# A change to a kernel

A Trainium2 kernel in raw Bass. Each change is traced through the code before it is run; then its result is given, and at the end why.

## The inputs

From the reference program:

~~~python
D_MODEL = 1024
BATCH = 1
SEQ = 256
DEPTH = 2
GRID_W = 64
NA_HEAD_DIM = 64
NA_HEADS = (D_MODEL // 2) // NA_HEAD_DIM
NA_WIN_H_MAX = 8
NA_WIN_W = 16
NA_QBLOCK_W = 16
NA_KBLOCK_W = NA_QBLOCK_W + NA_WIN_W
ML_HEADS = 4
ML_HEAD_DIM = (D_MODEL // 2) // ML_HEADS
ML_CHUNK = 64
D_A = NA_HEADS * NA_HEAD_DIM
D_B = ML_HEADS * ML_HEAD_DIM
D_MIX = D_A + D_B
AB_IN = 3 * D_A + 4 * D_B + 4 * ML_HEADS
CONV_W = 3
D_FF = ((8 * D_MODEL // 3 + 255) // 256) * 256
N_EVEN = (DEPTH + 1) // 2
N_ODD = DEPTH // 2
DEEPNORM_ALPHA = (2 * DEPTH) ** 0.25
DEEPNORM_BETA = (8 * DEPTH) ** -0.25
LN_EPS = 1e-5
kernel_name = "hybrid_natten_mlstm_shortconv_macaron"
_drawn_inputs = setup_inputs
def setup_inputs(seed: int = 0) -> dict:
    key = jax.random.key(seed)
    ks = jax.random.split(key, 16)
    nrm = jax.random.normal
    x = nrm(ks[0], (BATCH, SEQ, D_MODEL), jnp.float32)
    ln_g = 1.0 + 0.02 * nrm(ks[1], (DEPTH, 3, D_MODEL), jnp.float32)
    ln_b = 0.02 * nrm(ks[2], (DEPTH, 3, D_MODEL), jnp.float32)
    ffn_w_in = nrm(ks[3], (DEPTH, 2, D_MODEL, 2 * D_FF), jnp.float32) * D_MODEL ** -0.5
    ffn_w_out = nrm(ks[4], (DEPTH, 2, D_FF, D_MODEL), jnp.float32) * (D_FF ** -0.5 * DEEPNORM_BETA)
    ab_w_in = nrm(ks[5], (N_EVEN, D_MODEL, AB_IN), jnp.float32) * D_MODEL ** -0.5
    f_bias = jnp.linspace(3.0, 6.0, ML_HEADS, dtype=jnp.float32)
    zero_h = jnp.zeros((ML_HEADS,), jnp.float32)
    ab_gate_b = jnp.stack([zero_h, f_bias, zero_h, f_bias])[None] + 0.1 * nrm(ks[6], (N_EVEN, 4, ML_HEADS), jnp.float32)
    na_rpb = 0.02 * nrm(ks[7], (N_EVEN, NA_HEADS, 2 * NA_WIN_H_MAX - 1, 2 * NA_WIN_W - 1), jnp.float32)
    ml_gn_g = 1.0 + 0.02 * nrm(ks[8], (N_EVEN, D_B), jnp.float32)
    ab_w_out = nrm(ks[9], (N_EVEN, D_MIX, D_MODEL), jnp.float32) * (D_MIX ** -0.5 * DEEPNORM_BETA)
    sc_w_in = nrm(ks[10], (N_ODD, D_MODEL, 3 * D_MODEL), jnp.float32) * D_MODEL ** -0.5
    sc_conv_w = nrm(ks[11], (N_ODD, CONV_W, D_MODEL), jnp.float32) * CONV_W ** -0.5
    sc_conv_b = 0.02 * nrm(ks[12], (N_ODD, D_MODEL), jnp.float32)
    sc_w_out = nrm(ks[13], (N_ODD, D_MODEL, D_MODEL), jnp.float32) * (D_MODEL ** -0.5 * DEEPNORM_BETA)
    return {"x": x, "ln_g": ln_g, "ln_b": ln_b, "ffn_w_in": ffn_w_in, "ffn_w_out": ffn_w_out,
            "ab_w_in": ab_w_in, "ab_gate_b": ab_gate_b, "na_rpb": na_rpb, "ml_gn_g": ml_gn_g,
            "ab_w_out": ab_w_out, "sc_w_in": sc_w_in, "sc_conv_w": sc_conv_w,
            "sc_conv_b": sc_conv_b, "sc_w_out": sc_w_out}
def setup_inputs(seed=0):
    import zlib
    import numpy as np
    out = dict(_drawn_inputs(seed))
    spreads = {}
    factors = {'na_rpb': 8.0, 'ml_gn_g': 8.0, 'sc_conv_b': 8.0}
    for name, (base, spread) in spreads.items():
        noise = np.random.default_rng([zlib.crc32(name.encode()), seed]).standard_normal(out[name].shape)
        drawn = base * np.exp(spread * noise) if base else spread * noise
        out[name] = __import__('jax').numpy.asarray(drawn.astype(out[name].dtype))
    for name, factor in factors.items():
        out[name] = (out[name] * factor).astype(out[name].dtype)
    return out
~~~

## The kernel

This version passes the check below. Parts that the changes do not touch are left out, as marked.

~~~python
from contextlib import ExitStack
import numpy as np
import concourse.bass as bass
from concourse import mybir
ALU = mybir.AluOpType
ACT = mybir.ActivationFunctionType
F32 = mybir.dt.float32
F32R = mybir.dt.float32r
P = 128
D = 1024
S = 256
NT = S // P
KB = D // P
# ... lines 14 to 18 left out
ML_H, ML_D = 4, 128
# ... lines 20 to 22 left out
N_GATES = 4 * ML_H
# ... lines 24 to 26 left out
RING = 4
TILES = 4
LEAD = 3
FILL = 16
FFN, MIX, CONV = "ffn", "mix", "conv"
MIX_COLS = ["va", "qa", "ka", "qb", "kb", "vb", "ob"]
MIX_AT = {n: i for i, n in enumerate(["qa", "ka", "va", "qb", "kb", "vb", "ob"])}
TRANSPOSED = ("qb", "kb", "qa", "ka")
PHASES = [(FFN, FSTEPS, FKB), (MIX, len(MIX_COLS), KB), (FFN, FSTEPS, FKB),
          (FFN, FSTEPS, FKB), (CONV, 3 * D // 512, KB), (FFN, FSTEPS, FKB)]
CONV_STEPS = [(1, 0), (2, 0), (0, 0), (1, 1), (2, 1), (0, 1)]
USED = []
GROUP0, STEP0, BATCH0 = [], [], []
_g = _n = 0
_m = 4
for _kind, _steps, _kb in PHASES:
    GROUP0.append(_g)
    STEP0.append(_n)
    BATCH0.append(_m)
    _g += 2 * _steps + _kb // 2
    _n += _steps
    for _i in range(_steps):
# ... lines 49 to 55 stand in the diff
def x_batch(phase):
# ... lines 57 to 63 stand in the diff
def ml_bank(h):
    return 5 if h % 2 else 7
def splits_after(i, q):
    late = 3 if MIX_COLS[i] in TRANSPOSED else 2
    return [2 * i + LEAD] * (q == 0) + [2 * i + 1 + LEAD] * (q == late)
def constants():
# ... lines 70 to 77 left out
    cols.append(np.where((kc >= start) & (kc < start + WIN_W), 0, NEG)[:, ::-1])
# ... lines 79 to 86 left out
def build(nc, x, ln_g, ln_b, ab_gate_b, na_rpb, ml_gn_g, weights, gate_w, conv_taps, consts, out):
    ctx = ExitStack()
    with ctx:
        def sem(name):
            return ctx.enter_context(nc.semaphore(name))
        def sb(name, shape, dt=F32):
            return ctx.enter_context(nc.sbuf_tensor(name, shape, dt))
        raw = sb("raw", [P, RING, TILES * 512])
        w_hi = sb("w_hi", [P, RING, TILES * 512], F32R)
        w_lo = sb("w_lo", [P, RING, TILES * 512], F32R)
        xs = sb("xs", [P, NT, D])
        ax = sb("ax", [P, NT, D])
        xT_hi = sb("xT_hi", [P, KB, S], F32R)
        xT_lo = sb("xT_lo", [P, KB, S], F32R)
        gb = sb("gb", [P, 2, D])
        cst = sb("cst", [P, CONST_W])
# ... lines 103 to 109 stand in the diff
        rstd = sb("rstd", [P, 8])
        minus_half = sb("minus_half", [P, 8])
        small = sb("small", [P, 16, 16])
        ident = cst[:, 0:P]
        tri_f = cst[:, P:2 * P]
# ... lines 115 to 120 left out
        arena_at = -(-nc.sbuf_base // 32) * 32
        sb("arena", [P, ARENA // 4])
        at = {}
        def place(phase, name, shape, dt=F32):
            size = int(np.prod(shape[1:])) * 4
            offset = at.get(phase, 0)
            at[phase] = offset + size
            assert at[phase] <= ARENA, (phase, name, at[phase])
            return nc.alloc_sbuf_tensor_at(name, shape, dt, offset=arena_at + offset)
        hT_hi = place(FFN, "hT_hi", [P, FKB, S], F32R)
        hT_lo = place(FFN, "hT_lo", [P, FKB, S], F32R)
        hid = place(FFN, "hid", [P, 2, NT, 256])
        score = place(MIX, "score", [P, ML_H, 3 * S])
        yaT_hi = place(MIX, "yaT_hi", [P, 4, S], F32R)
        yaT_lo = place(MIX, "yaT_lo", [P, 4, S], F32R)
        q_ml = place(MIX, "q_ml", [P, 4, S])
        k_ml = place(MIX, "k_ml", [P, 4, S])
        ybT_hi = nc.alloc_sbuf_tensor_at("ybT_hi", [P, 4, S], F32R, offset=arena_at + at[MIX] - 8192)
        ybT_lo = nc.alloc_sbuf_tensor_at("ybT_lo", [P, 4, S], F32R, offset=arena_at + at[MIX] - 4096)
        q_na, k_na = (gb[:, j, :].rearrange("p (b n) -> p b n", b=4) for j in range(2))
        v_ml = place(MIX, "v_ml", [P, NT, 512])
        o_gate = place(MIX, "o_gate", [P, NT, 512])
# ... lines 143 to 148 stand in the diff
        h_ml = xs[:, :, 0:512]
        na_s = xs[:, :, 512:1024]
        cgT = place(CONV, "cgT", [P, 4, S])
        uT = place(CONV, "uT", [P, 4, S + 2])
        yT = place(CONV, "yT", [P, 4, S])
        zT = place(CONV, "zT", [P, 4, S])
        zT_hi = place(CONV, "zT_hi", [P, KB, S], F32R)
        zT_lo = place(CONV, "zT_lo", [P, KB, S], F32R)
        taps = sb("taps", [P, KB, 4])
        psum = ctx.enter_context(nc.psum_tensor("psum", [P, 8, 512], F32))
        def pair(p):
            return psum[:, 2 * p:2 * p + 2, :]
        raw_in = [sem(f"raw_in{i}") for i in range(RING)]
        hi_made = sem("hi_made")
        lo_made = sem("lo_made")
        group_used = sem("group_used")
        proj_ready = sem("proj_ready")
# ... lines 166 to 171 left out
        tp_lo = sem("tp_lo")
        acc_ready = sem("acc_ready")
# ... lines 174 to 177 left out
        v_step = sem("v_step")
        p_step = sem("p_step")
        x_in = [sem(f"x_in{t}") for t in range(NT)]
        ident_in = sem("ident_in")
        cst_in = sem("cst_in")
        gb_in = sem("gb_in")
        wg_in = sem("wg_in")
        wg_split = sem("wg_split")
# ... lines 186 to 191 stand in the diff
        row_ready = sem("row_ready")
        ml_s_ready = sem("ml_s_ready")
        ml_free = sem("ml_free")
        max_ready = sem("max_ready")
        ml_w_ready = sem("ml_w_ready")
# ... lines 197 to 222 left out
        def wait_batch_bank(e, m):
            if m >= 2:
                e.wait_ge(tp_lo, m - 1)
        @block.sync
        def _(sp):
            sp.dma_start(xs[:, 0, :], x[0, 0:P, :]).then_inc(x_in[0], 16)
            def fill(g, slot):
                if not isinstance(g, int) or g >= RING:
                    sp.wait_ge(lo_made, g - RING + 1)
                sp.dma_start(raw[:, slot, :], weights[bass.ds(g * P, P), :]).then_inc(raw_in[slot], FILL)
            fill(0, 0)
            fill(1, 1)
            sp.dma_start(xs[:, 1, :], x[0, P:S, :]).then_inc(x_in[1], 16)
            fill(2, 2)
            fill(3, 3)
            with sp.Fori(1, GROUPS // RING) as it:
                for slot in range(RING):
                    fill(it * RING + slot, slot)
            for g in range(GROUPS // RING * RING, GROUPS):
                fill(g, g % RING)
            for t in range(NT):
                for c in range(2):
                    sp.wait_ge(x_ready, 4 * LAST + 2 * t + c + 1)
                    sp.dma_start(out[0, t * P:(t + 1) * P, c * 512:(c + 1) * 512],
                                 xs[:, t, c * 512:(c + 1) * 512]).then_inc(out_done, 16)
            sp.wait_ge(out_done, 16 * 4)
        @block.gpsimd
        def _(pool):
            nc.gpsimd.memset(minus_half[:, :], -0.5).then_inc(p_step, 1)
            pool.wait_ge(lo_made, 4)
# ... lines 253 to 259 stand in the diff
            def rsqrt(n):
                nonlocal done
                done += 1
                pool.wait_ge(var_ready, done)
                nc.gpsimd.tensor_tensor(rstd[:, 0:n], var_eps[:, 0:n], minus_half[:, 0:n],
                                        ALU.pow).then_inc(rstd_ready, 1)
            for phase, (kind, _, _) in enumerate(PHASES):
                if phase:
                    pool.wait_ge(x_ready, 4 * phase)
                def norm_rows():
                    layer, i = divmod(phase, 3)
                    for j, v in enumerate((ln_g, ln_b)):
                        pool.dma_start(gb[:, j, :], v[layer, i, :].partition_broadcast(P)).then_inc(gb_in, 16)
# ... lines 273 to 279 stand in the diff
                            pool.dma_start(rpb[64 * r2:64 * r2 + 64, :, j, :],
                                           bass.AP(na_rpb.tensor, first,
                                                   [[1, 64], [RPB_R * RPB_C, NA_H], [1, GRID_W]])
                                           ).then_inc(rpb_in, 16)
                    pool.dma_start(gn_gain[:, :], ml_gn_g[0].partition_broadcast(P)).then_inc(gn_in, 16)
# ... lines 285 to 287 left out
                    nc.gpsimd.tensor_tensor(v, v, mask_na.unsqueeze(1).to_broadcast([P, NA_H * 6, GRID_W]),
                                            ALU.add).then_inc(rpb_made, 1)
# ... lines 290 to 292 left out
                for t in range(NT):
                    rsqrt(1)
        @block.tensor
        def _(pe):
            mm = nc.tensor.matmul
            def split_mm(ps, s_hi, s_lo, m_hi, m_lo, first, last):
                mm(ps, s_hi, m_hi, start=first, stop=False)
                mm(ps, s_hi, m_lo, start=False, stop=False)
                return mm(ps, s_lo, m_hi, start=False, stop=last)
            def tile(slot, i):
                return w_hi[:, slot, i * 512:(i + 1) * 512], w_lo[:, slot, i * 512:(i + 1) * 512]
# ... lines 304 to 307 left out
            def x_transposes(phase, t):
                for c in range(2):
                    m = x_batch(phase) + 2 * t + c
                    if phase == 0:
                        pe.wait_ge(x_in[t], 16)
                        pe.wait_ge(ident_in, 16)
                    else:
                        pe.wait_ge(x_ready, 4 * (phase - 1) + 2 * t + c + 1)
                    wait_batch_bank(pe, m)
                    transposes(m, [xs[:, t, (4 * c + k) * P:(4 * c + k + 1) * P] for k in range(4)])
            def natural_step(par, slots, g, after=None, new_x=None):
                for t in range(NT):
                    for c in range(2):
                        if t == 0:
                            pe.wait_ge(lo_made, g + 1 + c)
                        if new_x is not None:
                            pe.wait_ge(tp_hi, x_batch(new_x) + 2 * t + c + 1)
                        tok = slice(t * P, (t + 1) * P)
                        ps = pair(par)[:, t, :]
                        for i in range(4):
                            hi, lo = tile(slots[c], i)
                            mm(ps, xT_hi[:, 4 * c + i, tok], hi, start=(c, i) == (0, 0), stop=False)
                            mm(ps, xT_hi[:, 4 * c + i, tok], lo, start=False, stop=False)
                        if new_x is not None:
                            pe.wait_ge(tp_lo, x_batch(new_x) + 2 * t + c + 1)
                        for i in range(4):
                            hi, _ = tile(slots[c], i)
                            last = mm(ps, xT_lo[:, 4 * c + i, tok], hi, start=False, stop=(c, i) == (1, 3))
                        if (t, c) == (1, 0):
                            last.then_inc(group_used, 1)
                        if (t, c) == (0, 1):
                            last.then_inc(proj_ready, 1)
# ... lines 340 to 359 stand in the diff
                        last.then_inc(proj_ready, 1)
# ... lines 361 to 419 stand in the diff
                def hid_transposes(par, h_count, m_wait, bank):
                    pe.wait_ge(hid_ready, h_count)
                    pe.wait_ge(tp_lo, m_wait)
                    for i in range(4):
                        kk, t = divmod(i, 2)
                        last = nc.tensor.transpose(psum[:, 4 + bank, i * P:(i + 1) * P],
                                                   hid[:, par, t, kk * P:(kk + 1) * P], ident)
                    last.then_inc(tp_ready, 1)
                def step(s, off=0):
                    par = (n0 + off) % 2
                    g = s * 2 + (g0 + 2 * off)
                    slots = [(g0 + 2 * off) % RING, (g0 + 2 * off + 1) % RING]
# ... lines 432 to 441 left out
                    natural_step(par, slots, g, after, phase if first else None).then_inc(proj_ready, 1)
# ... lines 443 to 454 left out
                output(phase, lambda kb: hT_hi[:, kb, :], lambda kb: hT_lo[:, kb, :],
                       lambda: pe.wait_ge(hid_ready, h0 + FSTEPS - 1), lambda j: pe.wait_ge(tp_lo, lo0 + j), last_transposes)
            def mix(phase):
                g0, n0, m0 = GROUP0[phase], STEP0[phase], BATCH0[phase]
                def step(i):
                    if i >= 2:
                        pe.wait_ge(proj_saved, i - 1)
                    slots = [(g0 + 2 * i) % RING, (g0 + 2 * i + 1) % RING]
                    f = transposed_step if MIX_COLS[i] in TRANSPOSED else natural_step
                    f((n0 + i) % 2, slots, g0 + 2 * i, lambda q: small_work(i, q),
                      None if i else phase).then_inc(proj_ready, 1)
                    small_work(i, 3)
# ... lines 467 to 483 stand in the diff
                    mm(cum[:, 1, 0, :], tri_f, lf[:, 1, 0, :], start=False, stop=True)
                    mm(cum[:, 1, 1, :], tri_b, lf[:, 1, 1, :], start=True, stop=True)
                    mm(cum[:, 0, 1, :], ones, lf[:, 1, 1, :], start=True, stop=False)
                    mm(cum[:, 0, 1, :], tri_b, lf[:, 0, 1, :], start=False, stop=True).then_inc(cum_ready, 1)
                def rows_of(h):
                    r = small[:, 1, :].rearrange("p (t d h) -> p t d h", t=2, d=2)
                    pe.wait_ge(gate_v, 3)
                    if h:
                        pe.wait_ge(ml_free, h)
                    for d in range(2):
                        for t in range(NT):
                            c = (2 * d + t) * P
                            last = mm(psum[:, 7, c:c + P], r[:, t, d, h:h + 1].to_broadcast([P, P]), ident,
# ... lines 497 to 541 left out
                def na_scores(h):
                    blk, po = h // 2, 64 * (h % 2)
# ... lines 544 to 560 left out
                def na_pv(h):
                    blk, po = h // 2, 64 * (h % 2)
                    pe.wait_ge(na_t_saved, h + 1)
                    if h % 2 == 0 and h:
                        pe.wait_ge(ya_lo, blk)
                    for kh in range(2):
                        last = mm(psum[po:po + 64, 6, 0:S], v_na[:, kh, h * NA_D:(h + 1) * NA_D],
# ... lines 568 to 576 left out
                def small_work(i, q):
                    at = 4 * i + q
                    if at == 1:
                        x_transposes(phase, 1)
# ... lines 581 to 586 stand in the diff
                    if 0 <= at - NA_QUARTER < NA_H + 3:
                        na_slot(at - NA_QUARTER)
                    if at in QK_QUARTERS:
                        qk(QK_QUARTERS.index(at))
                    if at == ML_QUARTER:
# ... lines 592 to 596 left out
                x_transposes(phase, 0)
                for i in range(len(MIX_COLS)):
                    step(i)
                def wait_blocks(j):
                    if j == 0:
                        pe.wait_ge(ml_h_saved, ML_H)
                    if j == 2:
                        output_T(0)
                        output_T(1)
                    if j >= 2:
                        pe.wait_ge(yb_lo, j - 1)
                output(phase, lambda kb: (yaT_hi if kb < 4 else ybT_hi)[:, kb % 4, :],
                       lambda kb: (yaT_lo if kb < 4 else ybT_lo)[:, kb % 4, :],
                       lambda: pe.wait_ge(proj_saved, 7), wait_blocks)
# ... lines 611 to 625 stand in the diff
            for phase, (kind, _, _) in enumerate(PHASES):
                {FFN: ffn, MIX: mix, CONV: conv}[kind](phase)
        @block.scalar
        def _(act):
            copy = nc.scalar.copy
            act.dma_start(ident, consts[:, 0:P]).then_inc(ident_in, 16)
            counts = {"group": group_used, "proj": proj_ready, "acc": acc_ready}
            def split_hi(g, later=0):
                if g >= GROUPS:
                    return
                slot = g % RING
                act.wait_ge(raw_in[slot], later * FILL + (g // RING + 1) * FILL)
                if g >= RING:
                    which, value = USED[g - RING]
                    act.wait_ge(counts[which], later * {"group": 2, "proj": 4, "acc": 0}[which] + value)
                copy(w_hi[:, slot, :], raw[:, slot, :]).then_inc(hi_made, 1)
# ... lines 642 to 644 left out
            def x_in_phase(phase):
# ... lines 646 to 659 left out
                nc.scalar.mul(ax[:, :, :], xs[:, :, :], ALPHA).then_inc(ax_ready, 1)
            def ffn(phase):
                g0, n0, m0 = GROUP0[phase], STEP0[phase], BATCH0[phase]
                h0 = sum(k == FFN for k, _, _ in PHASES[:phase]) * FSTEPS
                lo0 = m0
                def evacuate(s, off):
                    par = (n0 + off) % 2
                    act.wait_ge(proj_ready, s * 2 + (2 * (n0 + off) + 2))
# ... lines 668 to 694 left out
                if phase == 0:
                    act.wait_ge(wg_in, 32)
                    copy(wg_hi[:, :, :], wg[:, :, :]).then_inc(wg_split, 1)
                for j in range(1, FKB // 2 - 1):
                    split_hi(g1 + j + LEAD)
            def mix(phase):
                g0, n0, m0 = GROUP0[phase], STEP0[phase], BATCH0[phase]
                dest = {"vb": v_ml[:, :, :], "ob": o_gate[:, :, :], "va": v_na[:, :, :], "qb": q_ml[:, :, :],
                        "kb": k_ml[:, :, :], "qa": q_na, "ka": k_na}
                def evacuate(i):
                    name = MIX_COLS[i]
                    act.wait_ge(proj_ready, 2 * (n0 + i) + 2)
# ... lines 707 to 719 left out
                def ml_exp(h):
                    act.wait_ge(max_ready, 1)
                    for d in range(2):
                        for t in range(NT):
                            lo, hi = region(d, t)
# ... lines 725 to 751 left out
                def save_na_T(h):
# ... lines 753 to 755 left out
                    copy(p_na[:, h % 2, :, :], psum[:, 4, :].rearrange("p (a n) -> p a n", a=2)
                         ).then_inc(na_t_saved, 1)
                def out_hi(blk):
                    act.wait_ge(na_o_ready, 2 * blk + 2)
                    copy(yaT_hi[:, blk, :], psum[:, 6, 0:S]).then_inc(ya_hi, 1)
                def na_slot(k):
                    if 0 <= k - 2 < NA_H:
                        save_na_T(k - 2)
                    if k < NA_H:
                        na_exp_of(k)
                    if k >= 4 and k % 2 == 0:
# ... lines 767 to 782 stand in the diff
                            ml_exp((16, 17, 20, 21).index(4 * i + q))
                        if 4 * i + q == 22:
                            act.wait_ge(gate_v, 4)
                            nc.scalar.activation(small[:, 8, :], small[:, 7, :], ACT.Exp,
                                                 scale=-1.0).then_inc(gate_a, 1)
# ... lines 788 to 794 left out
                split_hi(g1 + LEAD)
# ... lines 796 to 799 left out
            def conv(phase):
                g0, n0 = GROUP0[phase], STEP0[phase]
# ... lines 802 to 816 left out
        def _(dve):
            vec = nc.vector
            steps = 0
            def wait_step_result():
                dve.wait_ge(v_step, steps)
            def counted(ins):
                nonlocal steps
                steps += 1
                ins.then_inc(v_step, 1)
            def split_lo(g, slot=None):
                if isinstance(g, int):
                    if g >= GROUPS:
                        return
                    slot = g % RING
                dve.wait_ge(hi_made, g + 1)
                vec.tensor_tensor(w_lo[:, slot, :], raw[:, slot, :], w_hi[:, slot, :].bitcast(F32),
                                  ALU.subtract).then_inc(lo_made, 1)
            def batch_lo(m, hi, dst, view):
                dve.wait_ge(tp_hi, m + 1)
                vec.tensor_tensor(dst, view(batch_bank(m)), hi.bitcast(F32), ALU.subtract).then_inc(tp_lo, 1)
            def x_lo(phase, t, c):
                a = (slice(None), slice(4 * c, 4 * c + 4), slice(t * P, (t + 1) * P))
                batch_lo(x_batch(phase) + 2 * t + c, xT_hi[a], xT_lo[a],
                         lambda b: b.rearrange("p (k n) -> p k n", k=4))
            rstds = 0
            def norm(phase, scale):
                banks = [pair(acc_pair(phase)), psum[:, 6:8, :]]
# ... lines 844 to 857 stand in the diff
                    vec.tensor_scalar(var_eps[:, 0:1], mv[:, t, 1:2], EPS, None, ALU.add).then_inc(var_ready, 1)
                def scaled(t):
                    nonlocal rstds
                    rstds += 1
                    for c in range(2):
                        cs = slice(c * 512, (c + 1) * 512)
                        counted(vec.scalar_tensor_tensor(out=xs[:, t, cs], in0=xs[:, t, cs],
                                                         scalar=mv[:, t, 0:1], in1=gb[:, 0, cs],
                                                         op0=ALU.subtract, op1=ALU.mult))
                    dve.wait_ge(rstd_ready, rstds)
                    for c in range(2):
                        cs = slice(c * 512, (c + 1) * 512)
                        dve.wait_ge(v_step, steps - 1 + c)
                        vec.scalar_tensor_tensor(out=xs[:, t, cs], in0=xs[:, t, cs], scalar=rstd[:, 0:1],
                                                 in1=gb[:, 1, cs], op0=ALU.mult,
# ... lines 873 to 885 stand in the diff
                        x_lo(phase + 1, 1, c)
                    split_lo(GROUP0[phase + 1] - 1 + LEAD)
            def ffn(phase):
                g0, n0, m0 = GROUP0[phase], STEP0[phase], BATCH0[phase]
                h0 = sum(k == FFN for k, _, _ in PHASES[:phase]) * FSTEPS
                lo0 = m0
                def hidden(s, off):
                    par = (n0 + off) % 2
                    dve.wait_ge(silu_ready, s + (h0 + off + 1))
                    vec.tensor_tensor(hid[:, off % 2, :, :], hid[:, off % 2, :, :], pair(par)[:, :, 256:512],
                                      ALU.mult).then_inc(hid_ready, 1)
                def hid_lo(s, off):
                    dve.wait_ge(tp_hi, s + (lo0 + off + 1))
                    dst = bass.ds(s * 2 + 2 * off, 2)
                    vec.tensor_tensor(hT_lo[:, dst, :],
                                      psum[:, 4 + (m0 + off) % 2, :].rearrange("p (k n) -> p k n", k=2),
                                      hT_hi[:, dst, :].bitcast(F32), ALU.subtract).then_inc(tp_lo, 1)
# ... lines 903 to 918 left out
                split_lo(g1 + LEAD)
                hid_lo(FSTEPS - 1, 0)
                if phase == 0:
                    dve.wait_ge(wg_split, 1)
                    vec.tensor_tensor(wg_lo[:, :, :], wg[:, :, :], wg_hi[:, :, :].bitcast(F32),
                                      ALU.subtract).then_inc(wg_split, 1)
                for j in range(1, FKB // 2 - 1):
                    split_lo(g1 + j + LEAD)
                norm(phase, 0.5)
            def mix(phase):
                nonlocal rstds
                dve.wait_ge(cst_in, 16)
                g0, n0, m0 = GROUP0[phase], STEP0[phase], BATCH0[phase]
# ... lines 932 to 960 stand in the diff
                        for t in range(NT):
                            lo, hi = allowed(d, t)
                            r_lo, r_hi = region(d, t)
                            k = (t * 2 + d) * ML_H + h
                            mask = (mask_f if d == 0 else mask_b)
                            m_lo = mask_start(d, t)
                            last = vec.tensor_tensor_reduce(
                                score[:, h, r_lo:r_hi], psum[:, 7, d * S + lo:d * S + hi],
                                mask[:, m_lo:m_lo + hi - lo], 1.0, 0.0, ALU.add, ALU.max,
                                small[:, 14, k:k + 1])
                    last.then_inc(ml_free, 1)
                def stabilise():
                    dve.wait_ge(ml_free, 4)
                    vec.tensor_tensor(small[:, 7, :], small[:, 5, :], small[:, 14, :], ALU.add).then_inc(gate_v, 1)
                    vec.tensor_scalar(small[:, 6, :], small[:, 14, :], -1.0, None, ALU.mult).then_inc(max_ready, 1)
                def weigh(h):
                    dve.wait_ge(ml_s_ready, h + 1)
                    dve.wait_ge(ml_w_ready, h + 1)
                    for d in range(2):
                        for t in range(NT):
                            lo, hi = allowed(d, t)
# ... lines 982 to 988 left out
                def denominators():
# ... lines 990 to 992 left out
                    dve.wait_ge(gate_a, 3)
# ... lines 994 to 1015 left out
                def na_maxima(h):
# ... lines 1017 to 1029 left out
                    vec.tensor_scalar(small[:, 10, 2 * h:2 * h + 2], small[:, 12, 2 * h:2 * h + 2], -1.0, None,
                                      ALU.mult).then_inc(na_max, 1)
                def na_norm(h):
# ... lines 1033 to 1035 left out
                    for t in range(NT):
                        v = na_s[:, h % 2, t * S:(t + 1) * S]
                        c = 2 * h + t
                        last = vec.tensor_scalar(v, v, small[:, 13, c:c + 1], None, ALU.mult)
                    last.then_inc(na_p, 1)
                def out_lo(blk):
                    dve.wait_ge(ya_hi, blk + 1)
                    vec.tensor_tensor(yaT_lo[:, blk, :], psum[:, 6, 0:S],
                                      yaT_hi[:, blk, :].bitcast(F32), ALU.subtract).then_inc(ya_lo, 1)
                def na_slot(k):
                    if k < NA_H:
                        na_maxima(k)
                    if k >= 4 and k % 2 == 0:
# ... lines 1049 to 1059 stand in the diff
                            stabilise()
                        if 0 <= at - NA_QUARTER < NA_H + 3:
                            na_slot(at - NA_QUARTER)
                        if at in QK_QUARTERS:
                            weigh(QK_QUARTERS.index(at))
                        if at == QK_QUARTERS[-1]:
# ... lines 1066 to 1084 left out
                vec.tensor_scalar(var_eps[:, 0:8], agg[:, :, 1], EPS, None, ALU.add).then_inc(var_ready, 1)
# ... lines 1086 to 1088 left out
                for i in range(2):
# ... lines 1090 to 1097 left out
                    vec.tensor_tensor(h_ml[:, :, cs], h_ml[:, :, cs], o_gate[:, :, cs],
                                      ALU.mult).then_inc(yb_ready, 1)
                for i in range(2):
                    dve.wait_ge(yb_hi, i + 1)
                    vec.tensor_tensor(ybT_lo[:, 2 * i:2 * i + 2, :],
                                      psum[:, 4 + i, :].rearrange("p (k n) -> p k n", k=2),
                                      ybT_hi[:, 2 * i:2 * i + 2, :].bitcast(F32), ALU.subtract).then_inc(yb_lo, 1)
# ... lines 1105 to 1107 left out
            def conv(phase):
                g0, n0 = GROUP0[phase], STEP0[phase]
# ... lines 1110 to 1115 left out
                for i in range(n_steps):
                    part, j = CONV_STEPS[i]
                    src = pair((n0 + i) % 2).rearrange("p b (c n) -> p (b c) n", c=2)
                    dve.wait_ge(proj_ready, 2 * (n0 + i) + 2)
                    if part == 1:
                        vec.tensor_copy(cgT[:, :, :], src).then_inc(conv_read, 1)
                    if part == 2:
                        dve.wait_ge(conv_read, i)
                        vec.tensor_tensor(uT[:, :, 1:S + 1], src, cgT[:, :, :], ALU.mult).then_inc(conv_read, 1)
                        dve.wait_ge(conv_read, i + 1)
                        wait_step_result()
                        for tap in (1, 0, 2):
                            for b in range(4):
# ... lines 1129 to 1133 left out
                                else:
                                    dve.wait_ge(v_step, steps - 3)
# ... lines 1136 to 1138 left out
                    if part == 0:
# ... lines 1140 to 1142 left out
                        vec.tensor_tensor(zT[:, :, :], src, yT[:, :, :], ALU.mult).then_inc(conv_read, 1)
# ... lines 1144 to 1146 left out
                    if part == 0:
                        dve.wait_ge(z_hi, j + 1)
                        vec.tensor_tensor(zT_lo[:, 4 * j:4 * j + 4, :], zT[:, :, :],
                                          zT_hi[:, 4 * j:4 * j + 4, :].bitcast(F32),
                                          ALU.subtract).then_inc(z_lo, 1)
# ... lines 1152 to 1164 left out
def weight_groups(ffn_w_in, ffn_w_out, ab_w_in, ab_w_out, sc_w_in, sc_w_out):
    groups = np.empty((GROUPS, P, TILES * 512), np.float32)
    at = 0
# ... lines 1168 to 1176 left out
    for phase, (kind, _, _) in enumerate(PHASES):
# ... lines 1178 to 1192 left out
def kernel(**inputs):
# ... lines 1194 to 1206 left out
    for name, a in laid_out.items():
        a = np.ascontiguousarray(a)
        arrays[f"in_{name}"] = a
        args.append(nc.dram_tensor(f"in_{name}", a.shape, mybir.dt.from_np(a.dtype), kind="ExternalInput").ap())
    args.append(nc.dram_tensor("out_0", (1, S, D), F32, kind="ExternalOutput").ap())
# ... lines 1212 to 1214 left out
~~~

## The check

Each version is built for the chip and then run in the instruction-level simulator with its race detector on. The run must end, and the outputs must be finite and agree with the reference within bounds. A version can fail by a data race, a semaphore race, a deadlock, NaN or inf, wrong values, a read of memory that it has not written, or a refusal by the build. The simulator fills memory that was never written with NaN and refuses most reads of bytes that still belong to an earlier tile. The race detector takes semaphore waits and drains, with what follows from them, as order. Queue order serves between TensorE's matmuls and transposes, except in the row-tile case below; on another engine it does not order a compute instruction's write after an earlier compute instruction's read, whatever the distance. It also counts as data races, when nothing orders them, two engines on one PSUM bank and 32-partition quadrant, reads included; two matmuls from different row tiles of one tiling mode into one bank and quadrant; and two Pool instructions in which different Q7 cores both read or both write the same 16 partitions, the cores being counted from each operand's start partition. A wait on an engine's compute instruction covers its earlier compute instructions. Most reads of SBUF or PSUM bytes last written under another tensor's name are refused, padding included.

## Change 1, to the kernel above

~~~diff
--- before.py
+++ after.py
@@ -49,7 +49,7 @@
         USED += [("group", sum(u[0] == "group" for u in USED) + 1), ("proj", 2 * (STEP0[-1] + _i) + 2)]
     for _i in range(_kb // 2 - 1):
         USED.append(("group", sum(u[0] == "group" for u in USED) + 1))
-    USED.append(("acc", 2 * len(GROUP0)))
+    USED.append(("acc", 4 * len(GROUP0)))
     _m += (FSTEPS if _kind == FFN else 0) + 4
 GROUPS = _g
 LAST = len(PHASES) - 1
@@ -57,7 +57,7 @@
     return BATCH0[phase] - 4
 def acc_pair(phase):
     return (STEP0[phase] + PHASES[phase][1] + (PHASES[phase][0] == MIX)) % 2
-ROW_QUARTERS = [5, 7, 9, 11]
+ROW_QUARTERS = [7, 8, 9, 11]
 NA_QUARTER = 12
 QK_QUARTERS = [22, 23, 24, 25]
 ML_QUARTER = 27
@@ -103,7 +103,7 @@
         wg = sb("wg", [P, KB, N_GATES])
         wg_hi = sb("wg_hi", [P, KB, N_GATES], F32R)
         wg_lo = sb("wg_lo", [P, KB, N_GATES], F32R)
-        gate_bias = sb("gate_bias", [P, N_GATES])
+        gate_bias = sb("gate_bias", [N_GATES, 1])
         stats = sb("stats", [P, 2, 6])
         mv = sb("mv", [P, NT, 2])
         var_eps = sb("var_eps", [P, 8])
@@ -143,6 +143,8 @@
         v_na = place(MIX, "v_na", [P, NT, 512])
         p_na = place(MIX, "p_na", [P, 2, NT, S])
         p_ml = place(MIX, "p_ml", [P, 2, NT, S])
+        gates_T = nc.alloc_sbuf_tensor_at("gates_T", [N_GATES, S], F32,
+                                          offset=arena_at + at[MIX] - 4096)
         rpb = place(MIX, "rpb", [P, NA_H, 6, GRID_W])
         gn_gain = place(MIX, "gn_gain", [P, 512])
         norm_stats = place(MIX, "norm_stats", [P, 8, 8])
@@ -186,6 +188,7 @@
         rpb_in = sem("rpb_in")
         rpb_made = sem("rpb_made")
         gates_ready = sem("gates_ready")
+        gate_biased = sem("gate_biased")
         gate_v = sem("gate_v")
         gate_a = sem("gate_a")
         cum_ready = sem("cum_ready")
@@ -253,7 +256,7 @@
             pool.dma_start(cst[:, P:], consts[:, P:]).then_inc(cst_in, 16)
             pool.dma_start(wg[:, :, :], gate_w).then_inc(wg_in, 16)
             pool.dma_start(gate_bias[:, :],
-                           ab_gate_b[0].rearrange("a h -> (a h)").partition_broadcast(P)).then_inc(wg_in, 16)
+                           bass.AP(ab_gate_b.tensor, 0, [[1, N_GATES], [1, 1]])).then_inc(wg_in, 16)
             pool.dma_start(taps[:, :, :], conv_taps).then_inc(taps_in, 16)
             pool.wait_ge(p_step, 1)
             done = 0
@@ -273,7 +276,7 @@
                 if kind != MIX:
                     norm_rows()
                 else:
-                    pool.wait_ge(acc_ready, 2 * phase)
+                    pool.wait_ge(acc_ready, 4 * phase)
                     for r2 in range(2):
                         for j in range(6):
                             first = (5 - r2 + j) * RPB_C + RPB_C // 2 - (GRID_W - 1)
@@ -340,20 +343,22 @@
                         if after and (t, c) != (1, 1):
                             after(2 * t + c)
                 return last
-            def transposed_part(ps, slot, blk, ks, tok):
+            def transposed_part(ps, slot, blk, ks):
                 for k in ks:
                     hi, lo = tile(slot, k % 4)
-                    mm(ps, hi[:, blk], xT_hi[:, k, tok], start=k == 0, stop=False)
-                    mm(ps, hi[:, blk], xT_lo[:, k, tok], start=False, stop=False)
-                    last = mm(ps, lo[:, blk], xT_hi[:, k, tok], start=False, stop=k == KB - 1)
+                    mm(ps, hi[:, blk], xT_hi[:, k, :], start=k == 0, stop=False)
+                    mm(ps, hi[:, blk], xT_lo[:, k, :], start=False, stop=False)
+                    last = mm(ps, lo[:, blk], xT_hi[:, k, :], start=False, stop=k == KB - 1)
                 return last
             def transposed_step(par, slots, g, after=None, new_x=None):
                 pe.wait_ge(lo_made, g + 2)
                 for b in range(4):
                     for c in range(2):
+                        if new_x is not None and b == 0:
+                            pe.wait_ge(tp_lo, x_batch(new_x) + 3 + c)
                         last = transposed_part(pair(par)[:, b // 2, (b % 2) * S:(b % 2 + 1) * S],
                                                slots[c], slice(b * P, (b + 1) * P),
-                                               range(4 * c, 4 * c + 4), slice(0, S))
+                                               range(4 * c, 4 * c + 4))
                         if (b, c) == (3, 0):
                             last.then_inc(group_used, 1)
                     if b == 1:
@@ -361,59 +366,39 @@
                     if after and b < 3:
                         after(b)
                 return last
-            def transposed_first(par, slots, g, phase):
-                for t in range(NT):
-                    for b in range(4):
-                        for c in range(2):
-                            if b == 0:
-                                if t == 0:
-                                    pe.wait_ge(lo_made, g + 1 + c)
-                                pe.wait_ge(tp_lo, x_batch(phase) + 2 * t + c + 1)
-                            col = (b % 2) * S + t * P
-                            last = transposed_part(pair(par)[:, b // 2, col:col + P], slots[c],
-                                                   slice(b * P, (b + 1) * P), range(4 * c, 4 * c + 4),
-                                                   slice(t * P, (t + 1) * P))
-                            if (t, b, c) == (1, 3, 0):
-                                last.then_inc(group_used, 1)
-                    if t == 0:
-                        last.then_inc(proj_ready, 1)
-                        x_transposes(phase, 1)
-                return last
             def output(phase, hi, lo, wait_pair, wait_blocks, after=None):
                 g0 = GROUP0[phase] + 2 * PHASES[phase][1]
                 n_groups = PHASES[phase][2] // 2
                 banks = [pair(acc_pair(phase)), psum[:, 6:8, :]]
-                def block_mm(j, kk, t, kb_last):
+                def block_mm(j, kk, t, c):
                     kb = 2 * j + kk
-                    slot = (g0 + j) % RING
                     tok = slice(t * P, (t + 1) * P)
-                    for c in range(2):
-                        w1, w2 = tile(slot, 2 * kk + c)
-                        last = split_mm(banks[t][:, c, :], hi(kb)[:, tok], lo(kb)[:, tok], w1, w2,
-                                        kb == 0, kb == kb_last)
-                    return last
-                kb_last = 2 * n_groups - 1
+                    w1, w2 = tile((g0 + j) % RING, 2 * kk + c)
+                    return split_mm(banks[t][:, c, :], hi(kb)[:, tok], lo(kb)[:, tok], w1, w2,
+                                    kb == 0, kb == 2 * n_groups - 1)
                 wait_pair()
                 for j in range(n_groups - 2):
                     pe.wait_ge(lo_made, g0 + j + 1)
                     wait_blocks(j)
                     for kk in range(2):
                         for t in range(NT):
-                            last = block_mm(j, kk, t, kb_last)
+                            for c in range(2):
+                                last = block_mm(j, kk, t, c)
                             if (kk, t) == (1, 1):
                                 last.then_inc(group_used, 1)
                             if after:
                                 after(j, 2 * kk + t)
                 pe.wait_ge(lo_made, g0 + n_groups)
                 for t in range(NT):
-                    for j in range(n_groups - 2, n_groups):
-                        if t == 0:
-                            wait_blocks(j)
-                        for kk in range(2):
-                            last = block_mm(j, kk, t, kb_last)
-                        if t == 1 and j == n_groups - 2:
-                            last.then_inc(group_used, 1)
-                    last.then_inc(acc_ready, 1)
+                    for c in range(2):
+                        for j in range(n_groups - 2, n_groups):
+                            if (t, c) == (0, 0):
+                                wait_blocks(j)
+                            for kk in range(2):
+                                last = block_mm(j, kk, t, c)
+                            if (t, c) == (1, 1) and j == n_groups - 2:
+                                last.then_inc(group_used, 1)
+                        last.then_inc(acc_ready, 1)
             def ffn(phase):
                 g0, n0, m0 = GROUP0[phase], STEP0[phase], BATCH0[phase]
                 h0 = sum(k == FFN for k, _, _ in PHASES[:phase]) * FSTEPS
@@ -467,17 +452,21 @@
                 def gates():
                     pe.wait_ge(tp_lo, x_batch(phase) + 4)
                     pe.wait_ge(wg_split, 2)
+                    for k in range(KB):
+                        last = split_mm(psum[0:N_GATES, 4, 0:S], wg_hi[:, k, :], wg_lo[:, k, :],
+                                        xT_hi[:, k, :], xT_lo[:, k, :], k == 0, k == KB - 1)
+                    last.then_inc(gates_ready, 1)
+                def gate_transposes():
+                    pe.wait_ge(gate_biased, 1)
                     for t in range(NT):
-                        tok = slice(t * P, (t + 1) * P)
-                        for k in range(KB):
-                            last = split_mm(psum[:, 4, t * N_GATES:(t + 1) * N_GATES], xT_hi[:, k, tok],
-                                            xT_lo[:, k, tok], wg_hi[:, k, :], wg_lo[:, k, :],
-                                            k == 0, k == KB - 1)
+                        last = nc.tensor.transpose(psum[:, 5, t * N_GATES:(t + 1) * N_GATES],
+                                                   gates_T[:, t * P:(t + 1) * P],
+                                                   ident[0:N_GATES, 0:N_GATES])
                     last.then_inc(gates_ready, 1)
                 def cumulate():
                     pe.wait_ge(gate_v, 2)
                     pe.wait_ge(cst_in, 16)
-                    cum = psum[:, 5, 0:16].rearrange("p (t d h) -> p t d h", t=2, d=2)
+                    cum = psum[:, 4, 0:16].rearrange("p (t d h) -> p t d h", t=2, d=2)
                     lf = small[:, 0, :].rearrange("p (t d h) -> p t d h", t=2, d=2)
                     mm(cum[:, 0, 0, :], tri_f, lf[:, 0, 0, :], start=True, stop=True)
                     mm(cum[:, 1, 0, :], ones, lf[:, 0, 0, :], start=True, stop=False)
@@ -581,6 +570,8 @@
                     if at == 3:
                         gates()
                     if at == 4:
+                        gate_transposes()
+                    if at == 6:
                         cumulate()
                     if at in ROW_QUARTERS:
                         rows_of(ROW_QUARTERS.index(at))
@@ -611,15 +602,13 @@
             def conv(phase):
                 g0, n0 = GROUP0[phase], STEP0[phase]
                 x_transposes(phase, 0)
+                x_transposes(phase, 1)
                 for i in range(PHASES[phase][1]):
                     if i >= 2:
                         pe.wait_ge(conv_read, i - 1)
                     slots = [(g0 + 2 * i) % RING, (g0 + 2 * i + 1) % RING]
-                    if i == 0:
-                        last = transposed_first(n0 % 2, slots, g0, phase)
-                    else:
-                        last = transposed_step((n0 + i) % 2, slots, g0 + 2 * i)
-                    last.then_inc(proj_ready, 1)
+                    transposed_step((n0 + i) % 2, slots, g0 + 2 * i, None,
+                                    None if i else phase).then_inc(proj_ready, 1)
                 output(phase, lambda kb: zT_hi[:, kb, :], lambda kb: zT_lo[:, kb, :],
                        lambda: pe.wait_ge(conv_read, PHASES[phase][1] - 1),
                        lambda j: pe.wait_ge(z_lo, j // 2 + 1))
@@ -767,16 +756,18 @@
                         out_hi((k - 4) // 2)
                 x_in_phase(phase)
                 split_hi(g0 + LEAD)
-                act.wait_ge(gate_v, 1)
-                nc.scalar.activation(small[:, 3, :], small[:, 2, :], ACT.Exp).then_inc(gate_a, 1)
-                act.wait_ge(gate_a, 1)
-                nc.scalar.activation(small[:, 4, :], small[:, 3, :], ACT.Ln, bias=1.0).then_inc(gate_a, 1)
                 split_hi(g0 + 1 + LEAD)
                 for i in range(1, 7):
                     evacuate(i - 1)
                     for q in range(4):
                         for g in splits_after(i, q):
                             split_hi(g0 + g)
+                        if (i, q) == (1, 1):
+                            act.wait_ge(gate_v, 1)
+                            nc.scalar.activation(small[:, 3, :], small[:, 2, :], ACT.Exp).then_inc(gate_a, 1)
+                            act.wait_ge(gate_a, 1)
+                            nc.scalar.activation(small[:, 4, :], small[:, 3, :], ACT.Ln,
+                                                 bias=1.0).then_inc(gate_a, 1)
                         if 0 <= 4 * i + q - NA_QUARTER < NA_H + 3:
                             na_slot(4 * i + q - NA_QUARTER)
                         if 4 * i + q in (16, 17, 20, 21):
@@ -844,14 +835,14 @@
                 dve.wait_ge(gb_in, 32 * (phase + 1))
                 dve.wait_ge(ax_ready, phase + 1)
                 def sums(t, c):
-                    dve.wait_ge(acc_ready, 2 * phase + t + 1)
+                    dve.wait_ge(acc_ready, 4 * phase + 2 * t + c + 1)
                     cs = slice(c * 512, (c + 1) * 512)
                     counted(vec.scalar_tensor_tensor(out=xs[:, t, cs], in0=banks[t][:, c, :], scalar=scale,
                                                      in1=ax[:, t, cs], op0=ALU.mult, op1=ALU.add))
-                def moments(t, summed):
-                    for c in range(2):
-                        dve.wait_ge(v_step, summed - 1 + c)
-                        counted(vec.bn_stats(stats[:, c, :], xs[:, t, c * 512:(c + 1) * 512]))
+                def half_moments(t, c):
+                    wait_step_result()
+                    counted(vec.bn_stats(stats[:, c, :], xs[:, t, c * 512:(c + 1) * 512]))
+                def moments(t):
                     wait_step_result()
                     counted(vec.bn_aggr(mv[:, t, :], stats[:, :, :]))
                     wait_step_result()
@@ -873,13 +864,15 @@
                                                  op1=ALU.add).then_inc(x_ready, 1)
                 for c in range(2):
                     sums(0, c)
-                moments(0, steps)
+                    half_moments(0, c)
+                moments(0)
                 scaled(0)
                 for c in range(2):
                     sums(1, c)
                     if phase < LAST:
                         x_lo(phase + 1, 0, c)
-                moments(1, steps)
+                    half_moments(1, c)
+                moments(1)
                 scaled(1)
                 if phase < LAST:
                     for c in range(2):
@@ -932,29 +925,29 @@
                 pre = small[:, 12:14, :]
                 by = pre.rearrange("p t (d k h) -> p t d k h", d=2, k=2)
                 flat = lambda row: small[:, row, :].rearrange("p (t d h) -> p t d h", t=2, d=2)
-                dve.wait_ge(gates_ready, 1)
-                for t in range(NT):
-                    counted(vec.tensor_tensor(pre[:, t, :], psum[:, 4, t * N_GATES:(t + 1) * N_GATES],
-                                              gate_bias[:, :], ALU.add))
-                wait_step_result()
-                for t in range(NT):
-                    f = by[:, t, :, 1, :]
-                    last = vec.scalar_tensor_tensor(out=flat(2)[:, t], in0=f, scalar=-1.0, in1=f,
-                                                    op0=ALU.mult, op1=ALU.min)
-                last.then_inc(gate_v, 1)
-                split_lo(g0 + LEAD)
-                dve.wait_ge(gate_a, 2)
-                for t in range(NT):
-                    last = vec.scalar_tensor_tensor(out=flat(0)[:, t], in0=by[:, t, :, 1, :], scalar=0.0,
-                                                    in1=flat(4)[:, t], op0=ALU.min, op1=ALU.subtract)
-                last.then_inc(gate_v, 1)
-                split_lo(g0 + 1 + LEAD)
-                dve.wait_ge(cum_ready, 1)
-                counted(vec.tensor_copy(small[:, 5, :], psum[:, 5, 0:16]))
-                wait_step_result()
-                for t in range(NT):
-                    last = vec.tensor_tensor(flat(1)[:, t], by[:, t, :, 0, :], flat(5)[:, t], ALU.subtract)
-                last.then_inc(gate_v, 1)
+                def gate_rows():
+                    dve.wait_ge(gates_ready, 2)
+                    for t in range(NT):
+                        counted(vec.tensor_copy(pre[:, t, :], psum[:, 5, t * N_GATES:(t + 1) * N_GATES]))
+                    wait_step_result()
+                    for t in range(NT):
+                        f = by[:, t, :, 1, :]
+                        last = vec.scalar_tensor_tensor(out=flat(2)[:, t], in0=f, scalar=-1.0, in1=f,
+                                                        op0=ALU.mult, op1=ALU.min)
+                    last.then_inc(gate_v, 1)
+                def log_sigmoid():
+                    dve.wait_ge(gate_a, 2)
+                    for t in range(NT):
+                        last = vec.scalar_tensor_tensor(out=flat(0)[:, t], in0=by[:, t, :, 1, :], scalar=0.0,
+                                                        in1=flat(4)[:, t], op0=ALU.min, op1=ALU.subtract)
+                    last.then_inc(gate_v, 1)
+                def relative():
+                    dve.wait_ge(cum_ready, 1)
+                    counted(vec.tensor_copy(small[:, 5, :], psum[:, 4, 0:16]))
+                    wait_step_result()
+                    for t in range(NT):
+                        last = vec.tensor_tensor(flat(1)[:, t], by[:, t, :, 0, :], flat(5)[:, t], ALU.subtract)
+                    last.then_inc(gate_v, 1)
                 def maxima(h):
                     dve.wait_ge(row_ready, h + 1)
                     for d in range(2):
@@ -1049,11 +1042,22 @@
                         out_lo((k - 4) // 2)
                     if 0 <= k - 1 < NA_H:
                         na_norm(k - 1)
+                split_lo(g0 + LEAD)
+                split_lo(g0 + 1 + LEAD)
+                dve.wait_ge(gates_ready, 1)
+                vec.tensor_scalar(gates_T[:, :], psum[0:N_GATES, 4, 0:S], gate_bias[:, 0:1], None,
+                                  ALU.add).then_inc(gate_biased, 1)
                 for i in range(1, 7):
                     for q in range(4):
                         for g in splits_after(i, q):
                             split_lo(g0 + g)
                         at = 4 * i + q
+                        if at == 4:
+                            gate_rows()
+                        if at == 5:
+                            log_sigmoid()
+                        if at == 6:
+                            relative()
                         if at in ROW_QUARTERS:
                             maxima(ROW_QUARTERS.index(at))
                         if at == ROW_QUARTERS[-1]:
~~~

### Trace

1. The hunks in order.
   - The last group of each phase now waits for `acc` 4 per phase instead of 2.
   - `ROW_QUARTERS` becomes 7, 8, 9, 11.
   - `gate_bias` becomes `[16, 1]`, with a new DMA source.
   - `gates_T` `[16, 256]` is laid at `at[MIX] - 4096`.
   - A new semaphore `gate_biased` appears.
   - Pool waits for `acc_ready` 4 * phase.
   - `transposed_part` loses `tok`; `transposed_step` now waits on `tp_lo` when given `new_x`; `transposed_first` goes.
   - `output` closes each (t, c) bank separately.
   - Gates are computed as `[16, 256]` in bank 4, biased, and transposed into bank 5. `cum` moves to bank 4 at quarter 6.
   - Conv transposes both x tiles first.
   - ACT's Exp/Ln move to (1, 1).
   - `norm` takes sums and `bn_stats` per half.
   - DVE's gate work moves to quarters 4, 5 and 6.

2. `acc_ready` counts. `output` runs (0,0), (0,1), (1,0), (1,1), each with `last.then_inc(acc_ready, 1)`, so 4 per phase. `sums(t, c)` waits for 4 * phase + 2t + c + 1: 1, 2, 3, 4 in phase 0 and 21 to 24 in phase 5. `USED` holds 4 * len, which is 4 for phase 0. The next-to-last group is released at (1,1) with j == n_groups - 2, its last reader; the last group is held to `acc`. In `output`, one `group_used` per group but the last remains. These agree.

3. Does DVE read an accumulator while PE writes next to it? `sums(0, 0)` reads `banks[0][:, 0, :]` while PE writes `banks[0][:, 1, :]`. A pair is two banks of 512 fp32 and c picks the bank. The Trainium skill's PSUM page makes a bank 2 KiB and different banks free of collision, so this is clean. Early sums also write `xs`. In the mix phase `xs` holds `h_ml`, read by `output_T` inside `wait_blocks(2)`. That runs at (0,0), before the first `acc_ready`, and a wait on PE covers earlier instructions.

4. `norm` by hand. Steps: sums(0,0), wait, stats half 0, sums(0,1), wait, stats half 1, wait, `bn_aggr`, wait. Each `half_moments` waits for all counted steps, so its `xs` half has landed. For t = 1 `stats` is rewritten after the wait that follows `bn_aggr` of t = 0. `var_eps` is rewritten after `rstd_ready` was met in `scaled(0)`. `scaled` still counts its two own steps, so `steps - 1 + c` names them. It holds.

5. Whose bytes does `gates_T` take? MIX offsets: `score` 12288, the four 4096-byte tensors to 28672, `v_ml`, `o_gate`, `v_na` to 40960, `p_na` to 45056, `p_ml` to 49152. `gates_T` therefore covers 45056 to 46080 of partitions 0-15, the start of `p_ml`. In FFN, with FKB = 22, `hT_hi` and `hT_lo` end at 45056, so `hid` has the same bytes. DVE writes `gates_T` after `gates_ready` 1, which lies on PE behind every `hid` transpose of phase 0. ACT's `hid` writes were met through `silu_ready`. PE reads `gates_T` after `gate_biased` 1, under that name. A write of `p_ml` belongs to the heads' weights, after `gates_ready` 2 and the later `gate_v` chain. The lines that write `p_ml` are left out; on the printed lines, ACT's `ml_exp` needs `max_ready`, which follows.

6. Operands of the new gate path. The stationary `wg_hi[:, k, :]` is `[128, 16]`, the moving `xT_hi[:, k, :]` `[128, 256]`, the output `[16, 256]`: the contraction agrees and 256 columns fit a bank. `tensor_scalar` takes one PSUM input and a `[16, 1]` scalar, all on partitions 0-15. The transpose takes `[16, 128]` with a 16 by 16 identity and gives `[128, 16]` fp32, at columns 0 and 16. Both transposes use the same 16 rows, so no second row tile enters bank 5. The DMA reads 16 consecutive floats, one per partition, in the order a * 4 + h, which `by` unpacks as (d, k, h). Its arrival is covered: ACT waits `wg_in` 32, then DVE waits `wg_split` 1 in phase 0.

7. Banks 4 and 5. `x_batch(1)` is 15, so the last batches are 17 and 18, and `gates` waits for `tp_lo` 19, past all their readers. Bank 5 is written at quarter 4 and read by `gate_rows` after `gates_ready` 2. Bank 4 is overwritten by `cum` at quarter 6, after `gate_v` 2; DVE's bias read is earlier, behind `gate_biased`. The next user of bank 4 comes at quarter 14, behind `gate_v` 3 in `rows_of`, which covers DVE's copy of `cum`.

8. Can the new order lock up?
   - DVE does `split_lo(g0 + 3)` and `split_lo(g0 + 4)` first. ACT's `split_hi(g0 + 4)` needs the group release in PE step 0 at (1, 0), before `gates`.
   - PE step 1 waits for `lo_made` g0 + 4, given by the first of those.
   - At quarter 4 PE needs `gate_biased`, and DVE needs only `gates_ready` 1.
   - `split_lo(g0 + 5)` needs ACT's `evacuate(0)`, already fed by step 0.
   - `gate_rows` gives `gate_v` 1; ACT at (1, 1) gives `gate_a` 2; `log_sigmoid` gives `gate_v` 2; PE at 6 gives `cum_ready`; `relative` gives `gate_v` 3.
   - At quarter 7 DVE first splits g0 + 6, whose hi needs step 1's (3, 0) release, after quarter 6 on PE. Then `rows_of(0)` and `maxima(0)` meet.
   - At 8, PE waits for `ml_free` 1, given at 7. At 11, `split_lo(g0 + 8)` needs step 2's (3, 0), past quarter 10; `stabilise` follows.

   No cycle forms.

9. The conv hunk. Removing `transposed_first` drops its `tp_lo` waits. The replacement waits for x_batch + 3 for c = 0: batches (0,0), (0,1), (1,0). The blocks 0-3 of both token tiles are (0,0) and (1,0), so they are ready; c = 1 waits for all four. `x_transposes(phase, 1)` needs `x_ready` and `tp_lo` from `norm` of phase 3, neither of which needs conv step 0. `lo_made` g0 + 2 is reached in the preceding FFN: g1 + 9 + 3 is g0 + 1. The count of `proj_ready` stays two per step. The step writes the pair that phase 3's t = 0 sums read, behind `x_ready`.

10. Rows of `small`. `pre` (rows 12, 13) is read last by `relative`; `na_maxima` writes row 12 from quarter 12, behind PE scores issued after `gate_v` 3. `gate_a` still reaches 3 at quarter 22, and `gate_v` 4 comes from `stabilise` at 11.

11. Weighing: no fault is met on the printed lines. The riskiest access is `gates_T` over `hid` and `p_ml`. It is closed by `dve.wait_ge(gates_ready, 1)` before its write and `pe.wait_ge(gate_biased, 1)` before its read. What remains is unseen lines around `p_ml` and any other `acc_ready` wait. The forecast is a pass.

Verdict before the run: it passes the check (chance of passing: 84 in 100).

### Result

The version passed the check.

## Why change 1 passed

A near version failed with a data race:

~~~text
RaceCondition: Single-core race (core 0)
WRITE(gates_T_65) without proper synchronization with prior op WRITE(rpb_64) that updates rpb_in to 16, but this WRITE only waited on rpb_in >= 0. The prior op is SDMA packets on SWDGE queue 0 (qPoolDynamic) engines 0,1,2,3,4,5,6,7,8,9,10,11,12,13,14,15 (#6 on engine 0).
Prior Instruction I-166 :  PL DMACopy wait:S[acc_ready]>=4 out=[dt.float32@rpb_64_set:[[3072, 64], [384, 8], [1, 64]]] in=[dt.float32@in_na_rpb_set+107:[[1, 64], [465, 8], [1, 64]]] queue=qPoolDynamic mode=Copy oob_is_err=True cce_op=AluOpType.bypass single_packet=False ant_dge_precooked=False  update:S[rpb_in]+=16
[cut]
~~~

From that version to this one:

~~~diff
--- before.py
+++ after.py
@@ -144,7 +144,7 @@
         p_na = place(MIX, "p_na", [P, 2, NT, S])
         p_ml = place(MIX, "p_ml", [P, 2, NT, S])
+        gates_T = nc.alloc_sbuf_tensor_at("gates_T", [N_GATES, S], F32,
+                                          offset=arena_at + at[MIX] - 4096)
         rpb = place(MIX, "rpb", [P, NA_H, 6, GRID_W])
-        gates_T = nc.alloc_sbuf_tensor_at("gates_T", [N_GATES, S], F32,
-                                          offset=arena_at + at[MIX] - 8192)
         gn_gain = place(MIX, "gn_gain", [P, 512])
         norm_stats = place(MIX, "norm_stats", [P, 8, 8])
~~~

The likeliest place to break is the new name laid over other tensors, `offset=arena_at + at[MIX] - 4096`. Evaluated before `rpb` is placed, `at[MIX]` is 49152, so `gates_T` has bytes 45056 to 46080 on 16 partitions. That is the start of `p_ml`, and phase 0's `hid` (FKB = 22: 2 × 22528 = 45056). The last `hid` reads are PE transposes, behind DVE's own in-place multiply in `hidden` through `hid_ready`, and DVE first meets `dve.wait_ge(gates_ready, 1)`; PE's read waits for `gate_biased` 1.

The near version evaluates the offset after `rpb` (12288 bytes) is placed: 61440 - 8192 = 53248, inside `rpb`'s 49152 to 61440. Those bytes are filled by Pool DMAs that start after `pool.wait_ge(acc_ready, 4 * phase)`, the `acc_ready` >= 4 of I-166. `gates_ready` comes from PE and says nothing of `rpb_in`, so the message finds WRITE(`gates_T_65`) with `rpb_in` >= 0. The deciding rule, from the check and the message, is that a semaphore wait must order the two writes. The DMA skill page likewise makes the full completion increment the sign that data landed.

In the passing version no `rpb` byte is shared, so no wait on `rpb_in` is needed there. The lines that write `p_ml` are left out; that this overlap is ordered later rests on the pass.

On a chip. No chip run of this version is shown, and a pass in the simulator leaves that open.

The trace in hindsight. Step 5 decided it: it summed the offsets, gave `gates_T` 45056 to 46080, and tied the earlier `hid` accesses to `gates_ready` and `silu_ready`. That range ends below 49152, where `rpb` starts, though the step did not name the `rpb` DMA as the neighbouring danger.



Step 5 left the `p_ml` writers open because their lines are left out. Step 7's next user of bank 4 and step 3's `output_T` also rested partly on left-out lines. The result settles these doubts for the simulator only.

To carry over. When a new tensor is laid at an offset from a running arena total, evaluate the total at that line and list every tensor, DMA targets included, on those bytes; then find the semaphore wait that orders each against the first write.
